# Two mixer layers with product-key expert feed-forward and later gated blocks

A Trainium2 kernel in raw Bass, and a series of changes to it. Each change is traced through the code, then its result is given.

`Program` keeps one instruction list per engine; each `put` adds 1 to its engine's semaphore, each DMA adds 16 to its own, and `wait` turns ticks into semaphore waits. Each `mixer` layer projects queries, keys, values and a gated branch, runs attention on one half and a 31-tap convolution on the other, and adds the merged result to `XT`. Each `peer` layer picks top-16 keys on the vector engine while early expert products are spilled to DRAM, then walks 64 groups of two experts blocks, weighing them and multiplying by `peer_v`. Weights stream through a ring of four SBUF slots, operands are split into high and low `F32R` parts in `SR`, `HRs` and `AG`, and products rotate over eight PSUM banks. `bank_free`, `slot_free`, `p.release` and `phase` carry the ticks that order reuse.

## The inputs

The reference program's inputs, by name, type and shape:

~~~text
x: float32 [1, 256, 1024]
c: float32 [1, 1024]
ctx: float32 [1, 256, 1024]
c_ctx: float32 [1024]
w_mod: float32 [2, 1024, 6144]
b_mod: float32 [2, 6144]
w_in: float32 [2, 1024, 1792]
q_gain: float32 [2, 64]
k_gain: float32 [2, 64]
conv_w: float32 [2, 31, 512]
conv_b: float32 [2, 512]
ln_g: float32 [2, 512]
ln_b: float32 [2, 512]
beta_attn: float32 [2, 512]
beta_conv: float32 [2, 512]
w_o: float32 [2, 1024, 1024]
peer_wq: float32 [2, 1024, 1024]
peer_keys: float32 [2, 8, 2, 128, 64]
peer_u: float32 [2, 16384, 1024]
peer_v: float32 [2, 16384, 1024]
final_g: float32 [1024]
c_2: float32 [1, 1024]
w_ada_2: float32 [1, 1024, 9216]
b_ada_2: float32 [1, 9216]
g_pre_ff1_2: float32 [1, 1024]
g_post_ff1_2: float32 [1, 1024]
w1_gate_2: float32 [1, 1024, 2816]
w1_up_2: float32 [1, 1024, 2816]
w1_down_2: float32 [1, 2816, 1024]
g_pre_mix_2: float32 [1, 1024]
g_post_mix_2: float32 [1, 1024]
w_in_2: float32 [1, 1024, 1280]
attn_sinks_2: float32 [1, 8]
ssm_a_re_2: float32 [1, 32, 64]
ssm_a_im_2: float32 [1, 32, 64]
ssm_log_step_2: float32 [1, 32]
ssm_b_re_2: float32 [1, 32, 64, 16]
ssm_b_im_2: float32 [1, 32, 64, 16]
ssm_c_re_2: float32 [1, 32, 16, 64]
ssm_c_im_2: float32 [1, 32, 16, 64]
ssm_d_2: float32 [1, 512]
ssm_w_glu_2: float32 [1, 512, 512]
ssm_b_glu_2: float32 [1, 512]
g_attn_out_2: float32 [1, 512]
g_ssm_out_2: float32 [1, 512]
w_out_2: float32 [1, 1024, 1024]
g_pre_ff2_2: float32 [1, 1024]
g_post_ff2_2: float32 [1, 1024]
w2_gate_2: float32 [1, 1024, 2816]
w2_up_2: float32 [1, 1024, 2816]
w2_down_2: float32 [1, 2816, 1024]
~~~

## The kernel

This version passes the check below. Parts that the changes do not touch are left out, as marked.

~~~python
from contextlib import ExitStack
import numpy as np
import concourse.bass as bass
from concourse import mybir
F32 = mybir.dt.float32
F32R = mybir.dt.float32r
U32 = mybir.dt.uint32
ALU = mybir.AluOpType
ACT = mybir.ActivationFunctionType
AX = mybir.AxisListType
RING = 4
SLOT = 2048
AREA = 16300
EPS = 1e-6
FILL_A = (5, 5)
FILL_B = (9, 9)
FILL_C = (7, 7)
FILL_W = (1, 1)
TWO_PI = 6.283185307179586
VEC = {}
def _layout():
    n = 0
# ... lines 23 to 34 left out
CON = {}
def _con_layout():
    n = 0
    for name, w in (("ones", 128), ("blk", 128), ("ident", 128), ("rot", 128), ("cos", 256), ("sin", 256),
                    ("iota", 128), ("eps", 2), ("sel", 2)):
        CON[name] = (n, w)
        n += w
    CON["n"] = n
_con_layout()
class Program:
    def __init__(self, nc, ctx):
        self.nc, self.ctx = nc, ctx
        self.queue = {e: [] for e in ("pe", "act", "dve", "pool", "sp")}
        self.count = {e: 0 for e in self.queue}
        self.sem = {e: ctx.enter_context(nc.semaphore(f"done_{e}")) for e in self.queue}
        self.seen = {e: {} for e in self.queue}
        self.held = {}
    def new_sem(self, name):
        self.sem[name] = self.ctx.enter_context(self.nc.semaphore(name))
        self.count[name] = 0
        return name
    def wait(self, e, waits):
        todo = [waits]
        while todo:
# ... lines 59 to 65 left out
            if self.seen[e].get(s, 0) < v:
                self.seen[e][s] = v
                self.queue[e].append((s, v))
    def put(self, e, make, *waits):
        self.wait(e, list(waits) + [self.held.pop(e, None)])
        self.count[e] += 1
        self.queue[e].append((make, e, 1))
        return (e, self.count[e])
    def dma(self, e, sem, out, in_, *waits):
        self.wait(e, list(waits) + [self.held.pop(e, None)])
        self.count[sem] += 16
        self.queue[e].append((lambda eng: eng.dma_start(out, in_), sem, 16))
        return (sem, self.count[sem])
    def last(self, e):
        return (e, self.count[e])
    def phase(self, engines=("pe", "act", "dve")):
        now = [self.last(e) for e in engines]
        for e in list(engines) + ["pool"]:
            self.held[e] = [self.held.get(e), now]
    def emit(self, e, eng):
        for item in self.queue[e]:
            if len(item) == 2:
                eng.wait_ge(self.sem[item[0]], item[1])
            else:
                make, s, by = item
                make(eng).then_inc(self.sem[s], by)
def build(nc, A, out):
    with ExitStack() as ctx:
        _build(nc, ctx, A, out)
def _build(nc, ctx, A, out):
    pr = Program(nc, ctx)
    def sb(name, n):
        return ctx.enter_context(nc.sbuf_tensor(name, [128, n], F32))
    XT = sb("xT", 4096).rearrange("p (k t) -> p k t", k=8)
    fr = ctx.enter_context(nc.sbuf_tensor("fr", [128, 16384], F32R))
    HRs = [fr[:, 0:8192].rearrange("p (s k t) -> p s k t", s=2, k=8)]
    SR = [fr[:, 8192 + 2048 * i:8192 + 2048 * i + 2048].rearrange("p (s n) -> p s n", s=2) for i in range(2)]
    AG = [fr[:, 12288 + 2048 * i:12288 + 2048 * i + 2048].rearrange("p (s a t) -> p s a t", s=2, a=2) for i in range(2)]
    ACC = sb("acc", 4096).rearrange("p (k t) -> p k t", k=8)
# ... lines 105 to 111 left out
    PS = [ctx.enter_context(nc.psum_tensor(f"ps{i}", [128, 512], F32)) for i in range(8)]
    scratch = nc.dram_tensor("w_scratch", (16, 128, 32, 128), F32, kind="Internal").ap()
    gscratch = nc.dram_tensor("g_scratch", (128, 128, 512), F32, kind="Internal").ap()
    def C(name):
        o, w = CON[name]
        return con[:, o:o + w]
    def V(name, j=None, w=1):
        o, n = VEC[name]
        return vec[:, o:o + n] if j is None else vec[:, o + j:o + j + w]
    MOD = [mods[:, 96 * l:96 * l + 96].rearrange("p (m s) -> p m s", s=2) for l in range(2)]
    ADA = mods[:, 192:264]
# ... lines 123 to 125 left out
    def bank():
        while bank_next[0] % 8 in kept:
            bank_next[0] += 1
        b = bank_next[0] % 8
        bank_next[0] += 1
        return b
    pieces = []
    class Piece:
        def __init__(self, src, n):
            self.n = len(pieces)
            self.src, self.size = src, n
            self.release = None
            self.slot = self.n % RING
            self.ap = ringt[:, self.slot * SLOT:self.slot * SLOT + n]
            self.here = (slot_sem[self.slot], 16 * (self.n // RING + 1))
            pieces.append(self)
    slot_sem = [pr.new_sem(f"slot{i}") for i in range(RING)]
    def weight(w, c0, cols):
        k = w.shape[0] // 128
        src = w.rearrange("(k p) m -> p k m", p=128)[:, :, c0:c0 + cols]
        p = Piece(src, k * cols)
        p.w = p.ap.rearrange("p (k m) -> p k m", k=k)
        return p
    def mm(b, parts, *waits, first=True):
        def make(eng):
            for o, pairs in parts:
                for n, (lhs, rhs) in enumerate(pairs):
                    ins = eng.matmul(o, lhs, rhs, start=(n == 0), stop=(n == len(pairs) - 1))
            return ins
        return pr.put("pe", make, bank_free[b] if first else None, *waits)
    def tp(b, parts, *waits):
        def make(eng):
            for o, i in parts:
                ins = eng.transpose(o, i, C("ident"))
            return ins
        return pr.put("pe", make, bank_free[b], *waits)
    def act(o, i, f, *waits, **kw):
        return pr.put("act", lambda e: e.activation(o, i, f, **kw), *waits)
    def tt(o, a, b, op, *waits, e="dve"):
        return pr.put(e, lambda g: g.tensor_tensor(o, a, b, op), *waits)
    def ts(o, a, s1, s2, op0, op1, *waits, e="dve"):
        if op1 is None:
            return pr.put(e, lambda g: g.tensor_scalar(o, a, s1, None, op0), *waits)
        return pr.put(e, lambda g: g.tensor_scalar(o, a, s1, s2, op0, op1), *waits)
    def stt(o, a, s, b, op0, op1, *waits):
        return pr.put("dve", lambda g: g.scalar_tensor_tensor(out=o, in0=a, scalar=s, in1=b, op0=op0, op1=op1), *waits)
    def cp(o, i, *waits, e="dve"):
        if e == "act":
            return pr.put(e, lambda g: g.copy(o, i), *waits)
        return pr.put(e, lambda g: g.tensor_copy(o, i), *waits)
    M, AD, SU = ALU.mult, ALU.add, ALU.subtract
    def two_parts(hi, lo, x, *waits):
        t = cp(hi, x, *waits, e="act")
        return tt(lo, x, hi.bitcast(F32), SU, t, *waits)
    slot_free = [None] * 4
    slot_next = [0]
    def take_slot():
        i = slot_next[0] % len(SR)
        slot_next[0] += 1
        return i
    def split(x, shape, *waits):
        i = take_slot()
        t = two_parts(SR[i][:, 0, :], SR[i][:, 1, :], x, slot_free[i], *waits)
        v = [SR[i][:, s, :].rearrange("p (k m) -> p k m", k=shape) for s in range(2)]
        return i, v, t
    def three(lhs, rhs, terms):
        return [(lhs(a, k), rhs(b, k)) for k in terms for a, b in ((0, 0), (0, 1), (1, 0))]
    def project_all(w, order, T, t_in, take, lo=0, K=8):
# ... lines 194 to 197 left out
        made = []
        def ahead():
            if todo:
                c0, cols = todo.pop(0)
                p = weight(w, c0, cols)
                for i in range(cols // 128):
                    made.append((c0 // 128 + i, p, i))
# ... lines 205 to 229 left out
        def __init__(self, base=0):
            self.at = base
        def take(self, n):
            v = area[:, self.at:self.at + n]
            self.at += n
            assert self.at <= AREA, self.at
            return v
# ... lines 237 to 240 left out
    SC = scs[:, 0:256].rearrange("p (k s) -> p k s", s=32)
# ... lines 242 to 247 left out
    row_next = [0]
    def mod_vectors(w, c0, n, rhs, bias, dst, width, got):
        for j in range(n // 2):
            p = weight(w, 128 * c0 + 256 * j, 256)
            b = bank()
            def rows(eng, p=p, b=b):
                for i in range(2):
                    for q in range(4):
                        k = 2 * q + i
                        ins = eng.matmul(PS[b][32 * q:32 * q + 32, 0:256], rhs(k), p.w[:, k, :], start=(i == 0),
                                         stop=(i == 1))
                return ins
# ... lines 260 to 278 left out
        yield
    def mod_layer(l, c0, n, got):
        return mod_vectors(A["w_mod"][l], c0, n, lambda k: SC[:, k, :],
                           V(f"b_mod{l}", c0, n).unsqueeze(2).to_broadcast([128, n, 2]), MOD[l][:, c0:c0 + n, :], 2, got)
    def ada_layer(got):
        return mod_vectors(A["w_ada"], 0, 72, lambda k: SC2[:, k, :], V("b_ada"), ADA, 1, got)
    later = []
    def some(n):
        while n > 0 and later:
            if next(later[0], "end") == "end":
                later.pop(0)
                continue
            n -= 1
    def inverse_root(src, chunks, T, sq, rstd, n, eps_col, *waits, lhs="ones"):
        ts_sq = []
        for k in range(chunks):
            ts_sq.append(act(sq(k), src(k), ACT.Square, *waits))
        b = bank()
        t = mm(b, [(PS[b][:, 0:T], [(C(lhs), sq(k)) for k in range(chunks)])], ts_sq[-1], t_con)
        t = act(rstd, PS[b][:, 0:T], ACT.Sqrt, t, pr.last("dve"), scale=1.0 / n, bias=C("eps")[:, eps_col:eps_col + 1])
        bank_free[b] = t
        return pr.put("dve", lambda g: g.reciprocal(rstd, rstd), t)
    def add1(v):
        return ts(v, v, 1.0, None, AD, None, pr.last("dve"))
    def modulated(streams, T, mult_of, add_of, rstd, *waits, gain=None):
# ... lines 304 to 314 left out
        for k in range(8):
            for s, (a, z) in streams:
                done[k] = ts(ACC[:, k, a:z], ACC[:, k, a:z], mult_of(k, s), add_of(k, s), M, AD, done[k], *waits)
        for k in range(8):
            t2 = two_parts(HRs[0][:, 0, k, 0:T], HRs[0][:, 1, k, 0:T], ACC[:, k, 0:T], done[k])
        return t2
    BOTH = [(0, (0, 256)), (1, (256, 512))]
    def attend(q, kT, vtok, dest, lay, tiles, q0, sinks, bias, t_in, side=lambda: None):
        W_ = 128 * max(len(k) for k in tiles)
# ... lines 324 to 332 left out
        def scores(n):
# ... lines 334 to 336 left out
            N = 128 * len(keys)
# ... lines 338 to 341 left out
            S = PS[b][:, 0:N]
            P = P3[n % 3][:, 0:N]
# ... lines 344 to 359 left out
        def turn(n):
# ... lines 361 to 363 left out
            PT = PT2[kv]
# ... lines 365 to 376 left out
        def values(i, kv):
            base = 64 * kv
            PT = PT2[kv]
# ... lines 380 to 387 left out
            else:
                parts = [(PS[bo][base:base + 64, 128 * qt:128 * qt + 128],
                          [(vtok[:, kc, base:base + 64], PT[:, j, 128 * qt:128 * qt + 128])
                           for j, kc in enumerate(keys)]) for qt, keys in enumerate(tiles)]
            t = mm(bo, parts, t_pt)
            pt_free[kv] = t
            if kv == 1:
                t = cp(dest(i), PS[bo][:, 0:128 * nq], t)
                bank_free[bo] = t
                kept.discard(bo)
            return t
        LAG = 2
        for n in range(len(todo) + LAG + 1):
            if n < len(todo):
                scores(n)
            side()
            if 0 <= n - LAG < len(todo):
                turn(n - LAG)
            m = n - LAG - 1
            if m >= 0 and todo[m][2] == nq - 1:
                t = values(todo[m][0], todo[m][1])
        return t
    def merged(parts_of, T, beta, sq, rstd, t_ins):
        for half in range(2):
            t = inverse_root(lambda k: parts_of(half, k), 4, T, lambda k: sq[:, 4 * half + k, 0:T],
                             rstd[:, 0:T], 512, 0, t_ins[half], pr.last("pe"))
            ds = []
            for k in range(4):
                o = parts_of(half, k)
                ds.append(stt(o, o, beta(half, k), rstd[:, 0:T], M, M, t))
            for k in range(4):
                t = two_parts(HRs[0][:, 0, 4 * half + k, 0:T], HRs[0][:, 1, 4 * half + k, 0:T], parts_of(half, k), ds[k])
        return t
    def mixer(l):
        last = l == 1
        T = 512
        Tq = 256 if last else 512
        streams_q = BOTH[:1] if last else BOTH
        lay = Lay()
        q = lay.take(2048).rearrange("p (k t) -> p k t", k=4)
# ... lines 428 to 432 left out
        OT = lay.take(2048).rearrange("p (k t) -> p k t", k=4)
# ... lines 434 to 438 left out
        W = A["w_in"][l]
        t_ms = pr.put("pool", lambda g: g.memset(gp, 0.0))
        got = {}
        def take_qk(m, b, t):
            o = q[:, m, 0:Tq] if m < 4 else kk[:, :] if m == 4 else vT[:, :]
            t = cp(o, PS[b][:, 0:Tq if m < 4 else 512], t, e="act")
            bank_free[b] = t
            got[m] = t
        project_all(W, [0, 256], Tq, t_h, take_qk)
        project_all(W, [512], 512, t_h, take_qk)
        t_q, t_v = got[3], got[5]
        b = bank()
        t = tp(b, [(PS[b][:, 128 * c:128 * c + 128], vT[:, 128 * c:128 * c + 128]) for c in range(4)], t_v)
        t_vt = cp(vtok, PS[b][:, :].rearrange("p (c d) -> p c d", c=4), t, e="act")
        bank_free[b] = t_vt
        sgs = {}
        def turned():
            sizes = [Tq] * 4 + [512]
            X = [q[:, i, 0:Tq] for i in range(4)] + [kk[:, :]]
            gains = [V(f"q_gain{l}")] * 4 + [V(f"k_gain{l}")]
            sq, rs, rot = y[:, 0:2, :], y[:, 2:4, :], OT[:, 0, 0:256]
            t_sq, t_x, sq_free, rs_free = {}, {}, {}, {}
            for n in range(7):
                if n < 5:
                    t_sq[n] = act(sq[:, n % 2, 0:sizes[n]], X[n], ACT.Square, [got.get(min(n, 3)), got[4]], sq_free.get(n - 2))
                if 0 <= n - 1 < 5:
                    i, TT = n - 1, sizes[n - 1]
                    b = bank()
                    t = mm(b, [(PS[b][:, 0:TT], [(C("blk"), sq[:, i % 2, 0:TT])])], t_sq[i])
                    sq_free[i] = t
                    r_ = rs[:, i % 2, 0:TT]
                    t = act(r_, PS[b][:, 0:TT], ACT.Sqrt, t, rs_free.get(i - 2), scale=1.0 / 64, bias=C("eps")[:, 0:1])
                    bank_free[b] = t
                    t = pr.put("dve", lambda g, r_=r_: g.reciprocal(r_, r_), t)
                    t_x[i] = rs_free[i] = stt(X[i], X[i], gains[i], r_, M, M, t)
                if n >= 2:
                    i = n - 2
                    b = bank()
                    t = mm(b, [(PS[b][:, 0:256], [(C("rot"), X[i][:, 0:256])])], t_x[i])
                    t3 = tt(rot, PS[b][:, 0:256], C("sin"), M, t, got.get("qk"))
                    bank_free[b] = t3
                    t3 = tt(X[i][:, 0:256], X[i][:, 0:256], C("cos"), M, t)
                    got["qk"] = tt(X[i][:, 0:256], X[i][:, 0:256], rot, AD, t3)
                yield
        turning = turned()
        def take_u(m, b, t):
            if m >= 10:
                sg = tmps[m % 2][:, 0:Tq]
                t = act(sg, PS[b][:, 0:Tq], ACT.Sigmoid, t, sgs.get(("free", m % 2)))
                sgs[m - 10] = (sg, t)
                bank_free[b] = t
            else:
                i = m - 6
                sg, t1 = sgs[i]
                for s, (a, z) in streams_q:
                    got["g"] = tt(gp[:, i, s, 15:271], PS[b][:, a:z], sg[:, a:z], M, t, t1, t_ms)
                sgs[("free", m % 2)] = got["g"]
                bank_free[b] = got["g"]
        def take_u_and_turn(m, b, t):
            take_u(m, b, t)
            next(turning, None)
        project_all(W, [1280, 768, 1536, 1024], Tq, t_h, take_u_and_turn)
        for _ in turning:
            pass
        t_g, t_qk = got["g"], got["qk"]
        t_conv = {}
        def taps():
            for j in range(31):
                for i in range(4):
                    w = V(f"conv_w{l}", 31 * i + j)
                    for_s = gp[:, i, 0:len(streams_q), j:j + 256]
                    o = y[:, i, 0:Tq].rearrange("p (s t) -> p s t", t=256)
                    if j == 0:
                        t_conv[i] = ts(o, for_s, w, V(f"conv_b{l}", i), M, AD, t_g, t_qk)
                    else:
                        t_conv[i] = stt(o, for_s, w, o, M, AD, t_conv[i])
                    yield
        tap = taps()
        def side(n=4 if not last else 8):
            for _ in range(n):
                next(tap, None)
            some(2)
        lay_a = Lay(lay.at)
        t_in = [t_qk, t_vt]
        t_o = attend(q, kk, vtok, lambda i: OT[:, i, 0:256], lay_a, [[0, 1, 2, 3]] * 2, 0, None, None, t_in, side)
        if not last:
            lay_a = Lay(lay.at)
            pr.phase(("pe", "act", "dve"))
            t_o = attend(q, kk, vtok, lambda i: OT[:, i, 256:512], lay_a, [[2, 3]] * 2, 256, None, None, t_in, side)
        for _ in tap:
            pass
        t_y = list(t_conv.values())
        b = bank()
        t = mm(b, [(PS[b][:, 0:Tq], [(C("ones"), y[:, k, 0:Tq]) for k in range(4)])], t_y)
        mu = tmps[0][:, 0:Tq]
        t = ts(mu, PS[b][:, 0:Tq], 1.0 / 512, None, M, None, t)
        bank_free[b] = t
        for k in range(4):
            t1 = tt(y[:, k, 0:Tq], y[:, k, 0:Tq], mu, SU, t)
        t = inverse_root(lambda k: y[:, k, 0:Tq], 4, Tq, lambda k: ACC[:, k, 0:Tq], rstd[:, 0:Tq], 512, 1, t1)
        for k in range(4):
            t1 = stt(y[:, k, 0:Tq], y[:, k, 0:Tq], V(f"ln_g{l}", k), rstd[:, 0:Tq], M, M, t)
            t_c = act(y[:, k, 0:Tq], y[:, k, 0:Tq], ACT.Silu, t1, bias=V(f"ln_b{l}", k))
        t = merged(lambda h, k: (OT if h == 0 else y)[:, k, 0:Tq], Tq,
                   lambda h, k: V(f"beta_attn{l}" if h == 0 else f"beta_conv{l}", k), ACC, rstd, [t_o, t_c])
        def take_o(m, b, t):
            for s, (a, z) in streams_q:
                t2 = stt(XT[:, m, a:z], PS[b][:, a:z], MOD[l][:, 16 + m, s:s + 1], XT[:, m, a:z], M, AD, t, mod2[l])
            bank_free[b] = t2
        project_all(A["w_o"][l], [0, 256, 512, 768], Tq, t, take_o)
# ... lines 549 to 554 left out
    def peer(l):
        T = 256 if l == 1 else 512
        if l == 1:
            HRs[0] = fr[:, 0:4096].rearrange("p (s k t) -> p s k t", s=2, k=8)
            for i in range(2):
                SR.append(fr[:, 4096 + 2048 * i:4096 + 2048 * i + 2048].rearrange("p (s n) -> p s n", s=2))
                slot_free[2 + i] = pr.last("pe")
        nt = T // 128
        streams = BOTH[:1] if l == 1 else BOTH
        lay = Lay()
        GS = [lay.take(512) for _ in range(2)]
# ... lines 566 to 569 left out
        SW = [lay.take(256) for _ in range(4)]
        TS_ = lay.take(256).rearrange("p (h r) -> p h r", r=16)
        TI = lay.take(256).bitcast(U32).rearrange("p (h r) -> p h r", r=16)
# ... lines 573 to 578 left out
        OH = lay.take(8 * 256).rearrange("p (h c q j) -> p h c q j", h=2, c=2, q=4)
        stage = [ACC[:, 4 * i:4 * i + 4, :].rearrange("p k t -> p (k t)") for i in range(2)]
        keys = lay.take(1024).rearrange("p (h k) -> p h k", h=8)
        t_h = modulated(streams, T, lambda k, s: MOD[l][:, 32 + k, s:s + 1], lambda k, s: MOD[l][:, 24 + k, s:s + 1],
                        rstd, mod2[l])
        got = {}
        def take_q(m, b, t):
            t = cp(qT[:, m, 0:T], PS[b][:, 0:T], t, e="act")
            bank_free[b] = t
            got["q"] = t
        some(100)
        project_all(A["peer_wq"][l], [0, 256, 512, 768], T, t_h, take_q)
        t_q = got["q"]
        pk = Piece(A["keysT"][l], 1024)
        t_keys = cp(keys, pk.ap.rearrange("p (h k) -> p h k", h=8), pk.here, e="act")
        pk.release = t_keys
        u_piece = {}
        u_made = {}
        def u_split(a):
            if a % 2 == 0:
                u_piece[a // 2] = Piece(A["peer_uT"][l, a // 2], 2048)
            p = u_piece[a // 2]
            u_made[a] = split(p.ap[:, 1024 * (a % 2):1024 * (a % 2) + 1024], 8, p.here)
            p.release = [p.release, u_made[a][2], pr.last("act")]
        def u_high(a):
            if a % 2 == 0:
                u_piece[a // 2] = Piece(A["peer_uT"][l, a // 2], 2048)
            p = u_piece[a // 2]
            i = take_slot()
            x = p.ap[:, 1024 * (a % 2):1024 * (a % 2) + 1024]
            u_made[a] = (i, x, cp(SR[i][:, 0, :], x, slot_free[i], p.here, e="act"))
        def u_low(a):
            i, x, t = u_made[a]
            p = u_piece[a // 2]
            t = tt(SR[i][:, 1, :], x, SR[i][:, 0, :].bitcast(F32), SU, t, p.here, e="pool")
            p.release = [p.release, t, pr.last("act")]
            u_made[a] = (i, [SR[i][:, s, :].rearrange("p (k m) -> p k m", k=8) for s in range(2)], t)
        def u_product(a, steps):
            i, v, t = u_made.pop(a)
            b = bank()
            kept.add(b)
            pairs = three(lambda s, k: v[s][:, k, :], lambda s, k: HRs[0][:, s, k, 0:T], range(8))
            per = -(-len(pairs) // steps)
            for n in range(0, len(pairs), per):
                def make(eng, n=n):
                    for m in range(n, min(n + per, len(pairs))):
                        ins = eng.matmul(PS[b][:, 0:T], pairs[m][0], pairs[m][1], start=(m == 0),
                                         stop=(m == len(pairs) - 1))
                    return ins
                t = pr.put("pe", make, t, t_h, bank_free[b])
                yield None
            kept.discard(b)
            slot_free[i] = t
            yield (b, t)
        spilled = {}
        gs_free = [None, None]
        def spill(a, b, t):
            g = GS[a % 2][:, 0:T]
            t = act(g, PS[b][:, 0:T], ACT.Gelu, t, gs_free[a % 2])
            bank_free[b] = t
            spilled[a] = gs_free[a % 2] = pr.dma("pool", s_gst[a % 2], gscratch[a, :, 0:T], g, t)
        def early():
            u_split(0)
            a = 0
            while a in u_made:
                more = a < 125 and not ending
                for n, got_ in enumerate(u_product(a, 4)):
                    if got_ is None:
                        if n == 0 and more:
                            u_high(a + 1)
                        if n == 2 and more:
                            u_low(a + 1)
                        yield
# ... lines 652 to 654 left out
                yield
            while True:
                yield
        ending = []
        filling = early()
        def fill(n):
            for _ in range(n):
                next(filling)
# ... lines 663 to 669 left out
        def best16(sets):
            def each(f, waits):
                return [pr.put("dve", f(*x), w) for x, w in zip(sets, waits)]
            w0 = [x[4] for x in sets]
            t = each(lambda S, W, v, i, _: lambda g: g.max(v[:, 0:8], S), w0)
            t1 = each(lambda S, W, v, i, _: lambda g: g.match_replace(W, v[:, 0:8], S, -3.0e38), t)
            t = each(lambda S, W, v, i, _: lambda g: g.max_index(i[:, 0:8], v[:, 0:8], S), t)
            t2 = each(lambda S, W, v, i, _: lambda g: g.max(v[:, 8:16], W), t1)
            return each(lambda S, W, v, i, _: lambda g: g.max_index(i[:, 8:16], v[:, 8:16], W), t2)
        for tt_ in range(nt):
            for h4 in range(4):
# ... lines 681 to 688 left out
                for j in range(4):
                    hc = 2 * (4 * (h4 // 2) + j) + h4 % 2
                    sets.append((PS[b][:, 128 * j:128 * j + 128], SW[j][:, 0:128], TS_[:, hc, :], TI[:, hc, :],
                                 [t, pr.last("dve")]))
                t = best16(sets)
                bank_free[b] = t
                fill(FILL_A[l])
            t = cp(TIf, TI, t)
            bs = BS.rearrange("p (h r) -> p h r", r=16)
            bj = BJ.bitcast(U32).rearrange("p (h r) -> p h r", r=16)
            for h0 in (0, 4):
                cv = cand.rearrange("p (h a b) -> p h a b", h=4, a=16)
                t = tt(cv, tsv[:, h0:h0 + 4, 0, :].unsqueeze(3).to_broadcast([128, 4, 16, 16]),
                       tsv[:, h0:h0 + 4, 1, :].unsqueeze(2).to_broadcast([128, 4, 16, 16]), AD, t, pr.last("dve"))
                t = best16([(cand[:, 256 * j:256 * j + 256], SW[j], bs[:, h0 + j, :], bj[:, h0 + j, :], t)
                            for j in range(4)])
# ... lines 705 to 732 left out
            for tb in range(8):
                st = stage[n_st % 2]
                sv = st.rearrange("p (a t) -> p a t", t=16)
                for qd in range(4):
# ... lines 737 to 747 left out
                    quad += 1
                    t = cp(sv[:, :, 4 * qd:4 * qd + 4], PS[b][:, :].rearrange("p (t a) -> p a t", t=4), t,
                           stage_free[n_st % 2], t_h, e="act")
                    bank_free[b] = t
# ... lines 752 to 757 left out
                n_st += 1
        ending.append(True)
        while u_made or kept:
            fill(1)
        if len(spilled) % 2:
            u_split(len(spilled))
            for got_ in u_product(len(spilled), 1):
                pass
            spill(len(spilled), *got_)
        na = len(spilled)
        pr.phase()
        now = [stage_free[0], stage_free[1]]
        lay = Lay(base)
        WG = [lay.take(4096) for _ in range(2)]
        GL = [lay.take(1024).rearrange("p (a t) -> p a t", a=2) for _ in range(2)]
        ntb = T // 16
        w_read = [now, now]
        a_free = [now, now]
        gl_free = [now, now]
        t_w, t_a, vp, t_gl = {}, {}, {}, {}
        yb = []
        if l == 1:
            yb = [bank() for _ in range(4)]
            kept.update(yb)
        t_acc = None
        acc_there = {}
        held = max(na // 2 - 1, 0) if l == 0 else 0
        while bank_next[0] % 8:
            bank_next[0] += 1
        def load_w(g8):
            if g8 < 16:
                t_w[g8] = pr.dma("pool", s_wrd[g8 % 2], WG[g8 % 2][:, 0:8 * T].rearrange("p (b x) -> p b x", x=128),
                                 scratch[g8, :, 0:ntb, :], w_read[g8 % 2], t_stored)
                scratch_read[0] = t_w[g8]
        def load_g(g):
            if 2 * g < na:
                n = min(2, na - 2 * g)
                t_gl[g] = pr.dma("pool", s_grd[g % 2], GL[g % 2][:, 0:n, 0:T],
                                 gscratch[2 * g:2 * g + n, :, 0:T].rearrange("a b t -> b a t"), gl_free[g % 2],
                                 [spilled[x] for x in range(2 * g, 2 * g + n)], pr.last("dve"))
        def weigh(a, b, t):
            g, j = a // 2, a % 2
            x = GL[g % 2][:, j, 0:T]
            if b is not None:
                t = act(x, PS[b][:, 0:T], ACT.Gelu, t, gl_free[g % 2])
                bank_free[b] = t
            wv = WG[(a // 8) % 2][:, 0:8 * T].rearrange("p (b a t) -> p a b t", a=8, t=16)[:, a % 8]
            t = tt(x.rearrange("p (b t) -> p b t", t=16), x.rearrange("p (b t) -> p b t", t=16), wv, M, t,
                   t_w[a // 8])
            w_read[(a // 8) % 2] = t
            t = two_parts(AG[g % 2][:, 0, j, 0:T], AG[g % 2][:, 1, j, 0:T], x, t, a_free[g % 2])
            t_a[a] = t
            gl_free[g % 2] = t
        units = []
        for g in range(65):
            if g < 64:
                for a in (2 * g, 2 * g + 1):
                    units.append(("u", a))
            if g >= 1:
                units += [("v", g - 1, 0), ("v", g - 1, 1)]
        def prepare(u):
            if u[0] == "u":
                if u[1] >= na and u[1] not in u_made:
                    u_split(u[1])
            else:
                g, mh = u[1], u[2]
                if mh == 0:
                    p = Piece(A["peer_v"][l].rearrange("(g a b) d -> g b a d", g=64, a=2)[g], 2048)
                    vp[g] = p
                p = vp[g]
                src = p.ap.rearrange("p (a d) -> p a d", a=2)[:, :, 512 * mh:512 * mh + 512]
                sl = take_slot()
                v = [SR[sl][:, s, :].rearrange("p (a d) -> p a d", a=2) for s in range(2)]
                t = two_parts(v[0], v[1], src, slot_free[sl], p.here)
                p.release = [t, pr.last("act")]
                vp[(g, mh)] = (sl, v, t)
        load_w(0)
        load_w(1)
        load_g(0)
        load_g(1)
        work = [u for u in units if u[0] == "v" or u[1] >= na]
        ahead = 1 if l == 0 else 2
        for u in work[:ahead]:
            prepare(u)
        n = 0
        for u in units:
            if u[0] == "u" and u[1] < na:
                weigh(u[1], None, t_gl[u[1] // 2])
            else:
                if n + ahead < len(work):
                    prepare(work[n + ahead])
                n += 1
            if u[0] == "u":
                a = u[1]
                if a >= na:
                    for got_ in u_product(a, 1):
                        pass
                    weigh(a, *got_)
                if a % 8 == 7:
                    load_w(a // 8 + 2)
                if a % 2 == 1 and a >= 3:
                    load_g(a // 2 + 1)
            else:
                g, mh = u[1], u[2]
                sl, v, tv = vp[(g, mh)]
                for mi in range(4):
                    m = 4 * mh + mi
                    pairs = three(lambda s, a: v[s][:, a, 128 * mi:128 * mi + 128],
                                  lambda s, a: AG[g % 2][:, s, a, 0:T], range(2))
                    if l == 1:
                        o = PS[yb[m // 2]][:, 256 * (m % 2):256 * (m % 2) + 256]
                        def make(eng, o=o, pairs=pairs, g=g, m=m):
                            for n_, (x, y_) in enumerate(pairs):
                                ins = eng.matmul(o, x, y_, start=(g == 0 and n_ == 0 and m % 2 == 0),
                                                 stop=(g == 63 and n_ == 5 and m % 2 == 1), skip_group_check=True)
                            return ins
                        t = pr.put("pe", make, tv, t_a[2 * g + 1], bank_free[yb[m // 2]] if g == 0 else None)
                    elif g < held:
                        def make(eng, m=m, pairs=pairs, g=g):
                            for n_, (x, y_) in enumerate(pairs):
                                ins = eng.matmul(PS[m][:, 0:T], x, y_, start=(g == 0 and n_ == 0),
                                                 stop=(g == held - 1 and n_ == 5), skip_group_check=True)
                            return ins
                        t = pr.put("pe", make, tv, t_a[2 * g + 1], bank_free[m] if g == 0 else None)
                        if g == held - 1:
                            bank_free[m] = t_acc = cp(ACC[:, m, 0:T], PS[m][:, 0:T], t, now,
                                                      e="act" if m % 2 else "dve")
                            acc_there[m] = t_acc
                    else:
                        b = bank()
                        t = mm(b, [(PS[b][:, 0:T], pairs)], tv, t_a[2 * g + 1])
                        if g == 0:
                            t_acc = cp(ACC[:, m, 0:T], PS[b][:, 0:T], t, now)
                        else:
                            t_acc = tt(ACC[:, m, 0:T], ACC[:, m, 0:T], PS[b][:, 0:T], AD, t, acc_there.get(m))
                        bank_free[b] = t_acc
                slot_free[sl] = t
                a_free[g % 2] = t
        for m in range(8):
            for s, (a, z) in streams:
                src = PS[yb[m // 2]][:, 256 * (m % 2):256 * (m % 2) + 256] if l == 1 else ACC[:, m, a:z]
                t2 = stt(XT[:, m, a:z], src, MOD[l][:, 40 + m, s:s + 1], XT[:, m, a:z], M, AD,
                         t if l == 1 else t_acc)
        for b in yb:
            kept.discard(b)
            bank_free[b] = t2
        pr.phase()
    mod1, mod2, ada_ready = [[], []], [[], []], []
    def plus_one(l, a, got):
        got.append(ts(MOD[l][:, a:a + 8, :], MOD[l][:, a:a + 8, :], 1.0, None, AD, None, got[-1]))
    def plus_one_later(l, a, got):
        plus_one(l, a, got)
        yield
    later.append(mod_layer(0, 0, 16, mod1[0]))
    some(100)
    plus_one(0, 8, mod1[0])
# ... lines 914 to 925 left out
    for j in (1, 4, 7):
        t_ada = ts(ADA[:, 8 * j:8 * j + 8], ADA[:, 8 * j:8 * j + 8], 1.0, None, AD, None, t_ada)
    pr.held["dve"] = [pr.held.get("dve"), t_ada]
    lay = Lay()
    rstd = lay.take(256)
    t = inverse_root(lambda k: XT[:, k, 0:256], 8, 256, lambda k: ACC[:, k, 0:256], rstd, 1024, 0, pr.last("dve"))
    for k in range(8):
        t = stt(XT[:, k, 0:256], XT[:, k, 0:256], V("final_g", k), rstd, M, M, t)
    sqb = area[:, AREA - 2048:AREA].rearrange("p (k t) -> p k t", k=8)
    def add_normed(src, gain, gate, factor, rstd, t_in):
        t = inverse_root(lambda k: src[:, k, 0:256], 8, 256, lambda k: sqb[:, k, :], rstd, 1024, 0, t_in,
                         pr.last("pe"))
        if factor != 1.0:
            t = ts(rstd, rstd, factor, None, M, None, t)
        for k in range(8):
            t1 = stt(src[:, k, 0:256], src[:, k, 0:256], V(gain, k), rstd, M, M, t)
            t2 = stt(XT[:, k, 0:256], src[:, k, 0:256], ADA[:, 8 * gate + k:8 * gate + k + 1], XT[:, k, 0:256],
                     M, AD, t1)
        pr.phase()
        return t2
    X1 = [(0, (0, 256))]
    def feed_forward(n, j0):
        lay = Lay()
        rstd = lay.take(256)
        F = lay.take(22 * 256).rearrange("p (m t) -> p m t", m=22)
# ... lines 951 to 956 left out
        def finish(m, bg, tg, bu, tu):
            t1 = act(sg[m % 2], PS[bg][:, 0:256], ACT.Silu, tg, tf[0])
            bank_free[bg] = t1
            tf[0] = tt(F[:, m, :], sg[m % 2], PS[bu][:, 0:256], M, t1, tu)
            bank_free[bu] = tf[0]
        def take_gate(m, b, t):
            pend.append((m, b, t))
        def take_up(m, b, t):
            m_, bg, tg = pend.pop(0)
            assert m_ == m
            finish(m, bg, tg, b, t)
# ... lines 968 to 994 left out
        for m in range(8):
            b = bank()
            for kh in range(2):
# ... lines 998 to 1000 left out
                p.w = p.ap.rearrange("p (k m) -> p k m", k=11)
                def make(eng, p=p, kh=kh, b=b):
                    for k in range(11):
                        ins = eng.matmul(PS[b][:, 0:256], p.w[:, k, :], F[:, 11 * kh + k, :],
                                         start=(kh == 0 and k == 0), stop=(kh == 1 and k == 10))
                    return ins
# ... lines 1007 to 1015 left out
    OT = lay.take(2048).rearrange("p (k t) -> p k t", k=8)
# ... lines 1017 to 1025 left out
    def take_p(m, b, t):
        o = q[:, m, :] if m < 4 else kk if m == 4 else vT if m == 5 else uT[:, m - 6, :]
        got2["p"] = cp(o, PS[b][:, 0:256], t, e="act")
        bank_free[b] = got2["p"]
# ... lines 1030 to 1044 left out
    EC = lay.take(4096).rearrange("p (i t) -> p i t", i=16)
    ES = lay.take(4096).rearrange("p (i t) -> p i t", i=16)
# ... lines 1047 to 1052 left out
    BT = [lay.take(512).rearrange("p (c m) -> p c m", c=4) for _ in range(2)]
    CB = [lay.take(512).rearrange("p (i h) -> p i h", i=16) for _ in range(2)]
    keep = lay.at
    BB = [lay.take(512).rearrange("p (i h) -> p i h", i=16) for _ in range(2)]
# ... lines 1057 to 1059 left out
    D = lambda: pr.last("dve")
# ... lines 1061 to 1066 left out
    HI, MID, LO = 6.28125, 0.0019350051879882812, 3.019916e-07
# ... lines 1068 to 1099 left out
    def blocks(dst, src, t, scale=None):
        for s in range(2):
            t0 = ts(dst[64 * s:64 * s + 64, :, 16 * s:16 * s + 16], src[64 * s:64 * s + 64], scale or 1.0, None, M, None, t)
        return t0
# ... lines 1104 to 1141 left out
    ZA = [lay2.take(512).rearrange("p (s t) -> p s t", s=2) for _ in range(2)]
    ZB = [lay2.take(512).rearrange("p (s t) -> p s t", s=2) for _ in range(2)]
    ZS = [T1[:, 512 * i:512 * i + 512].rearrange("p (s t) -> p s t", s=2) for i in range(2)]
    XS = [T2[:, 512 * i:512 * i + 512].rearrange("p (s t) -> p s t", s=2) for i in range(2)]
# ... lines 1146 to 1198 left out
    def take_w(m, b, t):
        got2["w"] = cp(ACC[:, m, 0:256], PS[b][:, 0:256], t, e="act")
        bank_free[b] = got2["w"]
# ... lines 1202 to 1217 left out
    @block.sync
    def _(eng):
        pr.emit("sp", eng)
    @block.tensor
    def _(eng):
        pr.emit("pe", eng)
    @block.scalar
    def _(eng):
        pr.emit("act", eng)
    @block.vector
    def _(eng):
        pr.emit("dve", eng)
    @block.gpsimd
    def _(eng):
        pr.emit("pool", eng)
def constants():
    con = np.zeros((128, CON["n"]), np.float32)
    def put(name, a):
        o, w = CON[name]
        con[:, o:o + w] = a
# ... lines 1238 to 1266 left out
def kernel(**inputs):
    import concourse.bacc as bacc
    from concourse.bass_utils import run_bass_kernel_spmd
    I = {k: np.asarray(v) for k, v in inputs.items()}
    def cols(v):
        return v.reshape(-1, 128).T
    def heads(v):
        return v.reshape((2, 4, 64) + v.shape[1:]).swapaxes(0, 1).reshape(v.shape)
# ... lines 1275 to 1290 left out
    def in_cols(w):
        return np.concatenate([w[:, 0:512].reshape(-1, 2, 4, 64).swapaxes(1, 2).reshape(-1, 512), w[:, 512:]], 1)
    def out_rows(w):
        return np.concatenate([heads(w[0:512]), w[512:]], 0)
# ... lines 1295 to 1314 left out
    A = {k: nc.dram_tensor(f"in_{k}", v.shape, mybir.dt.from_np(v.dtype), kind="ExternalInput").ap()
         for k, v in arrays.items()}
    out = nc.dram_tensor("out_T", (1024, 256), F32, kind="ExternalOutput").ap()
# ... lines 1318 to 1321 left out
~~~

## The check

Each version is built for the chip and then run in the instruction-level simulator with its race detector on. The run must end, and the outputs must be finite and agree with the reference within bounds. A version can fail by a data race (a PSUM bank conflict among them), a semaphore race, a deadlock, NaN or inf, wrong values, a read of memory that it has not written, or a refusal by the build. The simulator fills memory that was never written with NaN and refuses most reads of bytes that still belong to an earlier tile.

## Change 1, to the kernel above

~~~diff
--- before.py
+++ after.py
@@ -509,7 +509,7 @@
                     for_s = gp[:, i, 0:len(streams_q), j:j + 256]
                     o = y[:, i, 0:Tq].rearrange("p (s t) -> p s t", t=256)
                     if j == 0:
-                        t_conv[i] = ts(o, for_s, w, V(f"conv_b{l}", i), M, AD, t_g, t_qk)
+                        t_conv[i] = ts(o, for_s, w, V(f"conv_b{l}", i), M, AD, t_g)
                     else:
                         t_conv[i] = stt(o, for_s, w, o, M, AD, t_conv[i])
                     yield
~~~

The change drops `t_qk` from the waits of the first convolution tap, which then waits on `t_g` alone. Two things are to be checked: whether `t_g` is a later vector tick than the last `got["qk"]` of `turned()`, and whether all accesses of `sq` and `rs` in `y` by the other engines end before that tap writes `y`.

The projection hands eight blocks, m = 6 to 13, to `take_u_and_turn`, which runs `take_u` and then one `next(turning)`. `turned()` yields seven times, for n = 0 to 6, so its last add is queued by the seventh call, and the eighth `take_u` comes behind it. That eighth block is a product block: block m below 10 reads `sgs[m - 6]`, which block m + 4 must already have stored. Its `got["g"]` is thus a later `dve` tick than the last `got["qk"]`, and a wait for `t_g` includes it.

`sq` is `y[:, 0:2, :]` and `rs` is `y[:, 2:4, :]`. For each of the five i, `ACT.Square` fills `sq`, the `blk` product waits `t_sq[i]`, `ACT.Sqrt` waits that product before writing `rs`, the `reciprocal` waits the `Sqrt`, and the `stt` giving `t_x[i]` waits the `reciprocal`. The accesses by `act` and `pe` are therefore over when `t_x[i]` counts. `t_x[4]` is put at n = 5, ahead of the last add and of `t_g`, so the tap finds `y` idle.

Verdict: it passes the check.

Result: the version passed the check.

## Change 2, to the kernel above

~~~diff
--- before.py
+++ after.py
@@ -599,7 +599,7 @@
                 u_piece[a // 2] = Piece(A["peer_uT"][l, a // 2], 2048)
             p = u_piece[a // 2]
             u_made[a] = split(p.ap[:, 1024 * (a % 2):1024 * (a % 2) + 1024], 8, p.here)
-            p.release = [p.release, u_made[a][2], pr.last("act")]
+            p.release = [u_made[a][2], pr.last("act")]
         def u_high(a):
             if a % 2 == 0:
                 u_piece[a // 2] = Piece(A["peer_uT"][l, a // 2], 2048)
~~~

The change makes `u_split` overwrite `p.release` with its own two ticks instead of appending to the earlier ones. Two things are to be checked: whether the new ticks cover both halves' reads when `u_split` makes both, and whether they cover an even half read by `u_low` on `pool` when `u_split(len(spilled))` takes the odd half.

`u_split` reads its half twice: an `act` copy fills the high part and a `dve` subtraction fills the low part and gives `u_made[a][2]`. When it makes both halves, the odd call comes second, so its vector tick and its `pr.last("act")` are both later than the even call's. Vector and scalar queues are strict FIFO, so the two later ticks cover all four reads of the piece.

`u_split(len(spilled))` runs when the count is odd, and the even half before it may have been read by `u_low` on `pool`. The entry in `spilled` for that even block exists only after `spill` queued its `ACT.Gelu`. That Gelu waits the product's tick, and the first part of the product in `u_product` waits `t`, the `pool` tick of `u_low`. The `act` copy inside `u_split` is queued behind the Gelu, so the `pr.last("act")` that it records stands for `pool`, then `pe`, then `act`. The slot's reload therefore follows the pool read although that tick is no longer listed.

Verdict: it passes the check.

Result: the version passed the check.

## Change 3, on top of change 2

~~~diff
--- before.py
+++ after.py
@@ -611,7 +611,7 @@
             i, x, t = u_made[a]
             p = u_piece[a // 2]
             t = tt(SR[i][:, 1, :], x, SR[i][:, 0, :].bitcast(F32), SU, t, p.here, e="pool")
-            p.release = [p.release, t, pr.last("act")]
+            p.release = [t, pr.last("act")]
             u_made[a] = (i, [SR[i][:, s, :].rearrange("p (k m) -> p k m", k=8) for s in range(2)], t)
         def u_product(a, steps):
             i, v, t = u_made.pop(a)
~~~

The change makes `u_low` overwrite `p.release` with its `pool` tick and the last `act` tick, dropping what the piece's other half recorded. Two things are to be checked: whether the odd half's `pool` tick covers the even half's `u_low` read, and whether the vector read of the ring slot in `u_split(0)` is ordered before that slot's reload once `u_low(1)` has set `p.release`.

From a = 2 on, the early blocks of a piece are both read by `u_low` on `pool`, the even one first. Each Q7 core works in strict FIFO order, and an instruction completes when all eight cores are done, so the odd block's tick includes the even block's read. That place holds.

`u_split(0)` reads the first half with an `act` copy and then with a `dve` subtraction, and puts the vector tick into `p.release`. During `u_product(0, 4)`, step n == 0 calls `u_high(1)` and step n == 2 calls `u_low(1)` on the same piece. `u_low(1)` now leaves only its `pool` tick and `pr.last("act")`. The pool read waits the `act` copy of `u_high(1)` and `p.here`; that copy waits `slot_free[i]` and `p.here`. The `act` instruction that does follow the subtraction, the Gelu of `spill(0)`, is queued later. With `RING = 4`, the piece for a = 8 and 9 reuses the slot, and its load may write `ringt` while the vector subtraction of block 0 has still to read it.

Verdict: it fails with a data race.

Result: the version failed with a data race.

~~~text
RaceCondition: Single-core race (core 0)
READ(ring) without proper synchronization with prior op WRITE(ring) that updates slot0 to 432, but this READ only waited on slot0 >= 416. The prior op is SDMA packets on HWDGE queue of SP (qSPDynamicHW) engines 0,1,2,3,4,5,6,7,8,9,10,11,12,13,14,15 (#104 on engine 0).
Prior Instruction I-273 :  SP DMACopy wait:S[done_pool]>=2 out=[dt.float32@ring_set:[[8192, 128], [1, 2048]]] in=[dt.float32@in_peer_uT_set+1048576:[[2048, 128], [1, 2048]]] queue=qSPDynamicHW mode=Copy oob_is_err=True cce_op=AluOpType.bypass single_packet=False ant_dge_precooked=True  update:S[slot0]+=16
[cut]
~~~

## Change 4, to the kernel above

~~~diff
--- before.py
+++ after.py
@@ -475,7 +475,7 @@
                     i = n - 2
                     b = bank()
                     t = mm(b, [(PS[b][:, 0:256], [(C("rot"), X[i][:, 0:256])])], t_x[i])
-                    t3 = tt(rot, PS[b][:, 0:256], C("sin"), M, t, got.get("qk"))
+                    t3 = tt(rot, PS[b][:, 0:256], C("sin"), M, t)
                     bank_free[b] = t3
                     t3 = tt(X[i][:, 0:256], X[i][:, 0:256], C("cos"), M, t)
                     got["qk"] = tt(X[i][:, 0:256], X[i][:, 0:256], rot, AD, t3)
~~~

The change drops `got.get("qk")` from the waits of the product that writes `rot` in `turned()`, leaving only the matmul's tick. Two things are to be checked: whether the previous step's add has finished reading `rot` before this write, given what `t_x[i]` and `bank_free[b]` order, and whether the add giving `got["qk"]` still follows both products through `t3`.

At n = 3, 4 and 5 a `reciprocal` and an `stt` are queued on `dve` between one add and the next write of `rot`. That `stt` waits the `reciprocal`, whose tick is later than the add, so the write is ordered. At n = 6 the test `0 <= n - 1 < 5` is false and neither is queued. The write for `X[4]` waits only its product, which waited `t_x[4]`. That tick was put at n = 5, ahead of the three instructions for `X[3]`: the product into `rot`, the `cos` product and the add. `bank()` rotates over eight banks, so `bank_free[b]` names a reader from before that add. The queue has seen the `cos` tick, one short of the add, so the write of `rot` in `area` races the add's read.

The add still waits `t3`, the `cos` tick, which is later than the `rot` product, so that place holds. On a chip the in-order vector queue has the two products of block m = 8 between read and write, so harm is unlikely; the check's rule is what breaks.

Verdict: it fails with a data race.

Result: the version failed with a data race.

~~~text
RaceCondition: Single-core race (core 0)
WRITE(area) without proper synchronization with prior op READ(area) which is DVE instruction #82, but this WRITE is only synchronized with DVE instructions through #81.
Prior Instruction I-26497 : DVE TensorTensor wait:S[done_dve]>=81 out=[dt.float32@area_set+1536:[[16300, 128], [1, 256]]] in=[dt.float32@area_set+1536:[[16300, 128], [1, 256]], dt.float32@area_set+7920:[[16300, 128], [1, 256]]] op=AluOpType.add  update:S[done_dve]++1
Current Instruction I-26504 : DVE TensorTensor wait:S[done_pe]>=41 out=[dt.float32@area_set+7920:[[16300, 128], [1, 256]]] in=[dt.float32@ps0_set:[[512, 128], [1, 256]], dt.float32@con_set+768:[[1156, 128], [1, 256]]] op=AluOpType.mult  update:S[done_dve]++1
~~~

## Change 5, on top of change 1

~~~diff
--- before.py
+++ after.py
@@ -475,7 +475,7 @@
                     i = n - 2
                     b = bank()
                     t = mm(b, [(PS[b][:, 0:256], [(C("rot"), X[i][:, 0:256])])], t_x[i])
-                    t3 = tt(rot, PS[b][:, 0:256], C("sin"), M, t, got.get("qk"))
+                    t3 = tt(rot, PS[b][:, 0:256], C("sin"), M, t)
                     bank_free[b] = t3
                     t3 = tt(X[i][:, 0:256], X[i][:, 0:256], C("cos"), M, t)
                     got["qk"] = tt(X[i][:, 0:256], X[i][:, 0:256], rot, AD, t3)
@@ -599,7 +599,7 @@
                 u_piece[a // 2] = Piece(A["peer_uT"][l, a // 2], 2048)
             p = u_piece[a // 2]
             u_made[a] = split(p.ap[:, 1024 * (a % 2):1024 * (a % 2) + 1024], 8, p.here)
-            p.release = [p.release, u_made[a][2], pr.last("act")]
+            p.release = [u_made[a][2], pr.last("act")]
         def u_high(a):
             if a % 2 == 0:
                 u_piece[a // 2] = Piece(A["peer_uT"][l, a // 2], 2048)
@@ -611,7 +611,7 @@
             i, x, t = u_made[a]
             p = u_piece[a // 2]
             t = tt(SR[i][:, 1, :], x, SR[i][:, 0, :].bitcast(F32), SU, t, p.here, e="pool")
-            p.release = [p.release, t, pr.last("act")]
+            p.release = [t, pr.last("act")]
             u_made[a] = (i, [SR[i][:, s, :].rearrange("p (k m) -> p k m", k=8) for s in range(2)], t)
         def u_product(a, steps):
             i, v, t = u_made.pop(a)
~~~

The change drops `got.get("qk")` from the wait before `rot` is written, and makes `u_split` and `u_low` overwrite `p.release`. Two things are to be checked: whether the previous add's read of `rot` is ordered before the next write of it, and whether every read of a ring slot, including the vector one in `u_split(0)`, precedes the slot's reload under the remaining ticks.

`rot` is one 256-column buffer in `area`, written once per step n = 2 to 6. Up to n = 5 an `stt` that waits a `reciprocal` put after the previous add stands ahead of the write. At n = 6 the `n - 1` part is skipped. The write for `X[4]` waits its product, which waited `t_x[4]`, a tick three below the add of `X[3]`; `bank_free[b]` comes from an older occupant of eight rotating banks. The add itself waited for the `cos` tick, so the queue is known complete only up to one instruction before the add, and its read of `rot` is unordered. A chip's in-order vector queue, with block m = 8's products between, is unlikely to be harmed.

The second place is a fault too. `u_low(1)` replaces the vector tick of `u_split(0)` by a `pool` and an `act` tick, neither of which follows that subtraction, so the slot may be reloaded under it. `rot` belongs to `mixer`, which runs ahead of `peer` in a layer, so its race is met first.

Verdict: it fails with a data race.

Result: the version failed with a data race.

~~~text
RaceCondition: Single-core race (core 0)
WRITE(area) without proper synchronization with prior op READ(area) which is DVE instruction #82, but this WRITE is only synchronized with DVE instructions through #81.
Prior Instruction I-26495 : DVE TensorTensor wait:S[done_dve]>=81 out=[dt.float32@area_set+1536:[[16300, 128], [1, 256]]] in=[dt.float32@area_set+1536:[[16300, 128], [1, 256]], dt.float32@area_set+7920:[[16300, 128], [1, 256]]] op=AluOpType.add  update:S[done_dve]++1
Current Instruction I-26502 : DVE TensorTensor wait:S[done_pe]>=41 out=[dt.float32@area_set+7920:[[16300, 128], [1, 256]]] in=[dt.float32@ps0_set:[[512, 128], [1, 256]], dt.float32@con_set+768:[[1156, 128], [1, 256]]] op=AluOpType.mult  update:S[done_dve]++1
~~~
